# A change to a kernel

A Trainium2 kernel in raw Bass. Each change is traced through the code before it is run; then its result is given, and at the end why.

## The inputs

From the reference program:

~~~python
D_MODEL = 1024
BATCH = 1
SEQ = 256
DEPTH = 2
MEM_LEN = 256
GROUP_WIDTH = D_MODEL // 2
D_MIX = 3 * GROUP_WIDTH
MOBA_HEAD_DIM = 64
MOBA_HEADS = GROUP_WIDTH // MOBA_HEAD_DIM
MOBA_BLOCK = 256
MOBA_TOPK = 3
MOBA_Q_CHUNK = 16
HGRN_HEAD_DIM = 128
HGRN_HEADS = GROUP_WIDTH // HGRN_HEAD_DIM
HGRN_CHUNK = 64
MEM_HEAD_DIM = 128
MEM_HEADS = GROUP_WIDTH // MEM_HEAD_DIM
ROPE_THETA = 500000.0
ROPE_DIM = MOBA_HEAD_DIM // 4
NORM_EPS = 1e-6
IN_COLS = 3 * GROUP_WIDTH + 3 * GROUP_WIDTH + GROUP_WIDTH + D_MIX
CHUNK = 64
RMS_EPS = 1e-6
DN_HEADS = 4
DN_DK = 128
DN_DV = 128
DN_CONV = 4
DN_QKV = 2 * DN_HEADS * DN_DK + DN_HEADS * DN_DV
DN_VAL = DN_HEADS * DN_DV
RET_HEADS = 4
RET_DK = 128
RET_DV = 128
RET_QK = RET_HEADS * RET_DK
RET_VAL = RET_HEADS * RET_DV
ROPE_BASE = 10000.0
GN_EPS = 1e-5
POOL_WINDOWS = (2, 4, 8, 16)
POOL_GROUPS = 4
POOL_GROUP = 128
POOL_WIDTH = POOL_GROUPS * POOL_GROUP
N_BRANCH = 3
D_FF = -(-8 * D_MODEL // (3 * 256)) * 256
def setup_inputs(seed=0):
    out = dict(first_inputs(seed))
    for name, value in second_inputs(seed + 1).items():
        if name != "x":
            out[name + "_2"] = value
    return out
def setup_inputs(seed=0):
    import zlib
    import numpy as np
    out = dict(_drawn_inputs(seed))
    spreads = {}
    factors = {'moba_q_norm': 8.0,
     'moba_k_norm': 8.0,
     'hgrn_o_norm': 3.495,
     'mem_norm_g': 8.0,
     'mem_q_norm': 8.0,
     'mem_k_norm': 8.0,
     'hgrn_lb_logits': 3.122,
     'dn_out_norm_2': 3.759,
     'ret_out_norm_2': 3.28}
    for name, (base, spread) in spreads.items():
        noise = np.random.default_rng([zlib.crc32(name.encode()), seed]).standard_normal(out[name].shape)
        drawn = base * np.exp(spread * noise) if base else spread * noise
        out[name] = __import__('jax').numpy.asarray(drawn.astype(out[name].dtype))
    for name, factor in factors.items():
        out[name] = (out[name] * factor).astype(out[name].dtype)
    return out
~~~

## The kernel

This version passes the check below. Parts that the changes do not touch are left out, as marked.

~~~python
import numpy as np
import concourse.bass as bass
from concourse import mybir
from contextlib import ExitStack
P = 128
S = 256
TT = S // P
D = 1024
KD = D // P
DEPTH = 2
G = D // 2
MEM = 256
F32_COLS = 512
NH_A, DH_A = 8, 64
# ... lines 15 to 20 left out
SLOTS = 4
POOL_WINDOWS = (2, 4, 8, 16)
LEVELS = (1, 2, 4, 8, 16, 32, 64)
NEG = -1.0e30
# ... lines 25 to 45 left out
    late = np.where(upper.T, 0.0, NEG)
# ... lines 47 to 106 left out
GROUPS = [(f"A{l}.{g}", k) for l in range(DEPTH) for g, k in GROUPS_1] + [(f"B{l}.{g}", k) for l in range(DEPTH) for g, k in GROUPS_2]
GROUP_NO = {g: n for n, (g, _) in enumerate(GROUPS)}
# ... lines 109 to 117 left out
        for k0 in range(0, k, UNIT_K):
# ... lines 119 to 124 left out
UNITS = weight_units()
# ... lines 126 to 137 left out
def parts_until(u):
    return sum(1 for v, _, _ in PARTS if v <= u)
def k_ends(group):
    if group in SPLIT_A and group[3] == "O":
        return 8, 3
    return 0, GROUPS[GROUP_NO[group]][1] - 1
def last_unit(group):
    return max(u for u, (g, _, _) in enumerate(UNITS) if g == GROUP_NO[group])
def first_unit(group):
    return min(u for u, (g, _, _) in enumerate(UNITS) if g == GROUP_NO[group])
def mixer_program(nc, w, out):
# ... lines 149 to 154 left out
    with ctx:
        def sb(name, shape, dt=F):
# ... lines 157 to 172 left out
        small = sb("small", [P, 512])
# ... lines 174 to 188 left out
        def region(at, *shape):
            n = int(np.prod(shape))
            assert at + n <= ARENA
            v = arena[:, at:at + n]
            if len(shape) == 1:
                return v
            names = "abcd"[:len(shape)]
            return v.rearrange(f"p ({' '.join(names)}) -> p {' '.join(names)}",
                               **{c: s for c, s in zip(names[:-1], shape[:-1])})
# ... lines 198 to 227 left out
        b_x, b_c, b_e = take(3072), take(3072), take(3072)
        b_ml, b_kb, b_kt, b_wt, b_ss, b_vn, b_qd, b_eg = (take(1024), take(1024), take(512), take(512), take(512),
                                                          take(1024), take(512), take(512))
        b_rst, b_gr, b_gm, b_mh = take(1536), take(512), take(1024), take(1024)
        b_tmp, b_mx, b_gd, b_pw, b_gf = take(1024), take(1024), take(128), take(512), take(1024)
        assert at <= ARENA, at
        xT3, cT3, e3 = region(b_x, 12, S), region(b_c, 12, S), region(b_e, 12, S)
        kT, qT, kbT = (region(b_x + 1024 * i, TT, NH, P) for i in range(3))
        decT, mT, atT = (region(b_c + 1024 * i, TT, NH, P) for i in range(3))
        inv, invT, yl = (region(b_e + 1024 * i, TT, NH, P) for i in range(3))
        gbc = region(b_ml, 8, P)
        decay = region(R2["G3"], TT, NH, P)
        ml, kb = region(b_ml, TT, NH, P), region(b_kb, TT, NH, P)
        ktl, wT_, ss_ = region(b_kt, NH, P), region(b_wt, NH, P), region(b_ss, NH, P)
# ... lines 242 to 248 stand in the diff
        sg = region(b_tmp, 2, 2, S)
        def part(name, at, *shape):
            assert at + int(np.prod(shape)) <= ARENA
            return nc.alloc_sbuf_tensor_at(name, [P, *shape], FR, offset=arena_byte + 4 * at)
        wt_rest = nc.alloc_sbuf_tensor_at("wt_rest", [P, SLOTS, UNIT_K, F32_COLS], FR, offset=wt_byte)
        wt_hi = [part(f"wt_hi{i}", [b_x + 2048, b_c + 1024, b_ml, b_kt][i], UNIT_K, F32_COLS) for i in range(SLOTS)]
        mix_hi = [part(f"mix_hi{i}", [b_rst, b_gm][i], UNIT_K, F32_COLS) for i in range(MIX_HI)]
# ... lines 256 to 270 left out
        mres = region(R2["Q"], TT, D)
# ... lines 272 to 280 left out
        gp = ctx.enter_context(nc.psum_tensor("gp", [P, 4, F32_COLS], F))
        mp = ctx.enter_context(nc.psum_tensor("mp", [P, 4, F32_COLS], F))
        loaded = {n: sem("loaded_" + n) for n in ("ident", "const", "const2", "rows", "rows_b", "x", "mem", "gain1", "early", "late", "ba")}
        w_loaded = [sem(f"w_loaded{i}") for i in range(SLOTS)]
        w_used = sem("w_used")
        group_read = [sem(f"group_read{i}") for i in range(2)]
# ... lines 287 to 294 left out
        def sig(name):
            if name not in named:
                named[name] = sem(name)
            return named[name]
# ... lines 299 to 308 left out
        def group_bank(group, t):
            return gp[:, 2 * (GROUP_NO[group] % 2) + t]
        def summed(group):
            return w_used, halves_until(last_unit(group))
# ... lines 313 to 399 left out
        def _(sp):
# ... lines 401 to 404 left out
            for u in range(len(UNITS)):
# ... lines 406 to 415 left out
                for dst, src in unit_loads(u):
                    sp.dma_start(dst, src).then_inc(w_loaded[u % SLOTS], 16)
            for t in range(TT):
                sp.wait_ge(sig("x_tile"), 2 * (3 * DEPTH) - TT + t + 1)
# ... lines 420 to 422 left out
        def _(pe):
# ... lines 424 to 432 left out
            def end(ins):
                ins.then_inc(step_done, 1)
            def transposes(step, tiles, *waits):
                begin(step, *waits)
                for j, tile in enumerate(tiles):
                    last = nc.tensor.transpose(bank(step)[:, P * j:P * j + P], tile, ident)
                end(last)
            def split_part(n, t_range, rows=None):
                u, k1, nk = PARTS[n]
                g, k0, _ = UNITS[u]
# ... lines 443 to 446 left out
                if group in BY_COLUMN:
                    h_hi, h_rest = columns_of(group)
                    for k in range(k1, k1 + nk):
                        for c in range(4):
                            o = group_bank(group, c // 2)[:, S * (c % 2):S * (c % 2) + S]
                            for i, (a, b) in enumerate(((hi, h_hi), (hi, h_rest), (rest, h_hi))):
                                last = nc.tensor.matmul(o, a[:, k, P * c:P * c + P], b[:, :, k0 + k, :],
                                                        start=(k0 + k == 0 and c % 2 == 0 and i == 0),
                                                        stop=(k0 + k == KD - 1 and i == 2), skip_group_check=True)
                else:
                    for t in t_range:
                        for k in range(k1, k1 + nk):
                            kk = k0 + k
                            s_hi, s_rest = rows_of(group, kk, t)
                            for i, (a, b) in enumerate(((s_hi, hi), (s_hi, rest), (s_rest, hi))):
                                last = nc.tensor.matmul(group_bank(group, t), a, b[:, k, :],
                                                        start=(kk == k_first and i == 0), stop=(kk == k_last and i == 2))
                return last
            def split_units(group, count, halfway=None):
                for _ in range(count):
                    u = state["unit"]
                    g, k0, _ = UNITS[u]
                    assert GROUPS[g][0] == group
                    state["unit"] += 1
                    if k0 == k_ends(group)[0] and g >= 2:
                        pe.wait_ge(group_read[g % 2], g // 2)
                    for n in range(parts_until(u - 1), parts_until(u)):
# ... lines 474 to 480 stand in the diff
                    for u in range(first, first + count):
# ... lines 482 to 493 stand in the diff
                for i in (2 * t, 2 * t + 1):
                    transposes(f"{prefix}{i}", [xs2[:, t, (4 * (i % 2) + j) * P:(4 * (i % 2) + j + 1) * P] for j in range(4)],
                               (sig("x_normed"), 2 * n + t + 1))
            def tile_taken(prefix, t):
                for i in (2 * t, 2 * t + 1):
# ... lines 499 to 505 stand in the diff
                    transposes(names(i), [src[:, t, (4 * q + j) * P:(4 * q + j + 1) * P] for j in range(4)],
                               (sig("x_normed"), 2 * n + t + 1))
            pe.wait_ge(loaded["ident"], 16)
            pe.wait_ge(loaded["rows"], 16 * 6)
            begin("colA")
            end(nc.tensor.transpose(bank("colA")[:, 0:COL_A_ROWS], small[0:COL_A_ROWS, 0:P], ident[0:COL_A_ROWS, 0:COL_A_ROWS]))
            for i in range(4):
                t, q = divmod(i, 2)
                transposes(f"memT{i}", [region(a_S, TT, D)[:, t, (4 * q + j) * P:(4 * q + j + 1) * P] for j in range(4)],
# ... lines 515 to 517 left out
            for l in range(DEPTH):
# ... lines 519 to 529 left out
                def hg_level(n):
                    src_q, src_k = (qs, ks) if n == 0 else (qmul[n % 2], kmul[n % 2])
                    for t in (range(TT) if n < 8 else (1,)):
                        begin(s(f"hg{n}_{t}"), (sig("hg_factors"), 9 * l + n + 1))
                        kt = t if n < 8 else 0
                        for h in range(NH):
                            last = nc.tensor.matmul(bank(s(f"hg{n}_{t}"))[:, P * h:P * h + P], src_k[:, h, kt * P:kt * P + P],
# ... lines 537 to 544 left out
                def mem_scores():
                    for h in range(NH):
                        begin(s(f"ms{h}"), read_out(s("kmT0")), read_out(s("kmT1")), read_out(s("qmT0")), read_out(s("qmT1")))
                        for t in range(TT):
                            last = nc.tensor.matmul(bank(s(f"ms{h}"), TT, MEM)[:, t, :].rearrange("p (a b) -> p a b", a=TT),
# ... lines 550 to 554 left out
                def mem_values():
                    for t in range(TT):
                        begin(s(f"om{t}"), *[read_out(s(f"mpt{h}")) for h in range(4)])
                        pe.wait_ge(group_read[GROUP_NO[s("VM")] % 2], GROUP_NO[s("VM")] // 2 + 1)
# ... lines 559 to 577 left out
                def attn_values():
                    for t in range(TT):
                        begin(s(f"oa{t}"), *[read_out(s(f"pt{h}")) for h in range(4, 8)])
                        pe.wait_ge(group_read[GROUP_NO[s("VA")] % 2], GROUP_NO[s("VA")] // 2 + 1)
# ... lines 582 to 590 left out
                def y_taken(j):
                    for t in range(TT):
                        pe.wait_ge(*read_out(s(f"yT{2 * j + t}")))
# ... lines 594 to 623 left out
                y_taken(1)
                split_units(s("O0"), 1)
                attn_values()
                split_units(s("O1"), 1)
                y_transposes(0)
                if l + 1 < DEPTH:
                    split_units(s("O1"), 1)
                    y_taken(0)
# ... lines 632 to 638 stand in the diff
                    n = GROUP_NO[s(g)]
                    return group_read[n % 2], n // 2 + 1
                rows_first(s("xT"), DEPTH + 2 * l)
                begin(s("ba"), (sig("ba_split"), 1))
                for t in range(TT):
                    for k in range(KD):
                        for i, h_part in enumerate((mix_hT_hi, mix_hT_rest)):
                            last = nc.tensor.matmul(bank(s("ba"))[:, 16 * t:16 * t + 16], h_part[:, t, k, :], w_ba_parts[:, l, k, :],
# ... lines 647 to 653 left out
                for t in range(TT):
                    begin(s(f"gb{t}"), (sig("gates_ready"), l + 1))
                    for h in range(NH):
                        last = nc.tensor.matmul(bank(s(f"gb{t}"))[:, P * h:P * h + P], gbc[:, NH * t + h, :], upper, start=True, stop=True)
# ... lines 658 to 671 left out
                for n, v in (("mm", kbT), ("at", qT)):
                    for t in range(TT):
                        begin(s(f"{n}{t}"), *[read_out(s(f"{m}{t}")) for m in ("kT", "qT", "kbT")])
                        for h in range(NH):
                            last = nc.tensor.matmul(bank(s(f"{n}{t}"))[:, P * h:P * h + P], kT[:, t, h, :], v[:, t, h, :], start=True, stop=True)
                        end(last)
                split_units(s("DZ"), 1)
                def quad(step, lhs, rhs, *waits):
                    begin(step, *waits)
                    for h in range(NH):
                        last = nc.tensor.matmul(bank(step)[:, P * h:P * h + P], lhs(h), rhs(h), start=True, stop=True)
# ... lines 683 to 702 left out
                                nc.tensor.matmul(o, rst[:, 1, h, :], reg("B", "RV")[:, 0, P * h:P * h + P], start=True, stop=False)
                            last = nc.tensor.matmul(o, (rst[:, 0, h, :], rst_late[:, h, :])[t], reg("B", "RV")[:, t, P * h:P * h + P],
                                                    start=(t == 0), stop=True)
# ... lines 706 to 750 left out
                last = len(LEVELS) - 1
# ... lines 752 to 759 left out
                for h in range(NH):
                    nc.tensor.matmul(bank(s("vn1"))[:, P * h:P * h + P], invT[:, 1, h, :], vb[:, 1, h, :], start=True, stop=False)
                    last = nc.tensor.matmul(bank(s("vn1"))[:, P * h:P * h + P], wT_[:, h, :], ss_[:, h, :], start=False, stop=True)
# ... lines 763 to 768 left out
                for h in range(NH):
                    nc.tensor.matmul(bank(s("do1"))[:, P * h:P * h + P], qd[:, h, :], ss_[:, h, :], start=True, stop=False)
                    last = nc.tensor.matmul(bank(s("do1"))[:, P * h:P * h + P], atT[:, 1, h, :], vn[:, 1, h, :], start=False, stop=True)
# ... lines 772 to 774 left out
                for t in range(TT):
                    transposes(s(f"oT_d{t}"), [reg("B", "Q")[:, t, P * q:P * q + P] for q in range(4)], (sig("dn_out"), l + 1))
                split_units(s("G1"), 1)
                def sum_transposes(j):
                    for t in range(TT):
                        transposes(s(f"yT{2 * j + t}"), [reg("B", f"G{2 + j}")[:, t, P * q:P * q + P] for q in range(4)],
                                   (sig("mix_sum"), 2 * l + j + 1))
# ... lines 782 to 796 stand in the diff
                    split_units(s(f"F{BY_ROW}"), 1)
                for j in range(BY_ROW + 1, FF_G):
                    split_units(s(f"F{j}"), 2)
                for j in range(BY_ROW):
                    pe.wait_ge(*read_out(s(f"fh{j}")))
                for c in range(-(-KF // UNIT_K)):
                    if 2 * c >= BY_ROW:
# ... lines 804 to 810 stand in the diff
            chain = [0]
            def a(ins):
                chain[0] += 1
                ins.then_inc(a_chain, 1)
                act.wait_ge(a_chain, chain[0])
            def move(name, func=ACT.Copy, dst=None):
                act.wait_ge(*summed(name))
                dst = reg(name[0], name[3:]) if dst is None else dst
                nc.scalar.activation(dst, group_banks(name), func).then_inc(group_read[GROUP_NO[name] % 2], 1)
            def move_memory(name):
                act.wait_ge(*summed(name))
                for t in range(TT):
                    ins = nc.scalar.activation(reg("A", name[3:])[:, t], group_bank(name, t), ACT.Copy, scale=small[:, 504 + t:505 + t])
                ins.then_inc(group_read[GROUP_NO[name] % 2], 1)
            rounded = [0]
            def round_weights(count):
                while rounded[0] < count:
                    u, k, nk = PARTS[rounded[0]]
                    act.wait_ge(w_loaded[u % SLOTS], unit_value[u])
                    i = mixer_index(u)
                    if u == last_unit(f"A{DEPTH - 1}.O1"):
                        act.wait_ge(*summed(f"A{DEPTH - 1}.Z0"))
                    elif GROUPS[UNITS[u][0]][0] in SPLIT_A:
                        n = first_index(u)
                        if n in (24, 25):
                            act.wait_ge(*computed(f"A{GROUPS[UNITS[u][0]][0][1]}.hg8_1"))
                        elif n > 25 or (u > n and n < 2):
                            act.wait_ge(*part_used(u - 4, k))
                        elif u >= 2:
                            act.wait_ge(*part_used(u - 2, k))
                    elif i is not None and i >= MIX_HI:
                        mixer = MIX_UNITS[int(GROUPS[UNITS[u][0]][0][1])]
                        if i < 2 * MIX_HI:
                            act.wait_ge(w_used, halves_until(mixer[0] - 1))
                        else:
                            act.wait_ge(*part_used(mixer[i - 2 * MIX_HI if i < 3 * MIX_HI else i - MIX_HI], k))
                    nc.scalar.activation(rounded_part(u)[:, k:k + nk, :], wt[:, u % SLOTS, k:k + nk, :], ACT.Copy)\
                        .then_inc(w_rounded, 1)
                    rounded[0] += 1
            def x_square(n, t, junk):
                if n > 0:
                    act.wait_ge(sig("x_tile"), 2 * (n - 1) + t + 1)
                nc.scalar.activation(junk, x[:, t, :], ACT.Square, accum_out=small[:, 360 + t:361 + t]).then_inc(sig("x_sq"), 1)
            for name, src in (("norm_g", "norm_g"), ("mem_norm_g", "mem_norm_g"), ("mix_pre", "mix_pre_norm_2"),
                              ("ffn_pre", "ffn_pre_norm_2"), ("lb", "hgrn_lb_logits"), ("pool_scale", "pool_scale_2")):
                r0, k = COL_A[name]
                act.dma_start(small[r0:r0 + DEPTH * k, 0:P], w[src].rearrange("l (k p) -> (l k) p", p=P)).then_inc(loaded["rows"], 16)
            act.dma_start(small[0:TAP_ROWS, P:2 * P], w["dn_conv_2"].rearrange("l w (k p) -> (l w k) p", p=P)).then_inc(loaded["rows_b"], 16)
            for name, src in (("ret_g", "ret_out_norm_2"), ("do_g", "dn_out_norm_2"), ("mq_g", "mem_q_norm"), ("mk_g", "mem_k_norm"),
                              ("ho_g", "hgrn_o_norm")):
                r0, k = COL_B[name]
                act.dma_start(small[r0:r0 + DEPTH * k, P:2 * P], w[src].rearrange("l (k p) -> (l k) p", p=P)).then_inc(loaded["rows_b"], 16)
# ... lines 863 to 876 left out
            for l in range(DEPTH):
                s = lambda n: f"A{l}.{n}"
                def round_until(i):
                    round_weights(parts_until(first_unit(s("KM")) + i))
# ... lines 881 to 996 left out
                for t in range(TT):
                    act.wait_ge(*computed(s(f"hgo{t}")))
                    nc.scalar.activation(region(a_B, TT, G)[:, t], bank(s(f"hgo{t}")), ACT.Square).then_inc(sig("ho_squared"), 1)
# ... lines 1000 to 1025 left out
            def h_round(prefix, gain, t, dst):
                for i in (2 * t, 2 * t + 1):
                    st = f"{prefix}{i}"
                    act.wait_ge(*computed(st))
                    for k in range(4):
                        ins = nc.scalar.activation(dst[:, t, 4 * (i % 2) + k, :], bank(st, 4, P)[:, k, :], ACT.Copy,
                                                   scale=gain[:, 4 * (i % 2) + k:4 * (i % 2) + k + 1])
                    ins.then_inc(sig("h_rounded"), 1)
            for l in range(DEPTH):
                s = lambda n: f"B{l}.{n}"
                def next_rows(t, n, upcoming, rows_out):
                    if t == 1 and upcoming:
# ... lines 1038 to 1053 stand in the diff
                        next_rows(t, DEPTH, next_units("B0.RQ"), lambda t: h_round("B0.xT", col("mix_pre", 0), t, mix_hT_hi))
                def round_until(i):
                    round_weights(parts_until(MIX_UNITS[l][0] + i))
                def evacuate(step, dst, src, scale=1.0):
                    act.wait_ge(*computed(s(step)))
# ... lines 1059 to 1064 stand in the diff
                act.wait_ge(sig("ba_in"), l + 1)
                nc.scalar.activation(small[:, 16:24], small[:, 24:32], ACT.Sigmoid).then_inc(sig("beta_ready"), 1)
                a(nc.scalar.activation(small[:, 40:48], small[:, 32:40], ACT.Exp, scale=-1.0))
                a(nc.scalar.activation(small[:, 48:52], a_log[:, l], ACT.Exp))
                nc.scalar.activation(small[:, 40:48], small[:, 40:48], ACT.Ln, bias=1.0).then_inc(sig("gate_parts"), 1)
                round_until(6)
# ... lines 1071 to 1073 left out
                for j, g in enumerate("QKV"):
                    round_until(2 * j + 7)
                    act.wait_ge(*summed(s(g)))
# ... lines 1077 to 1090 left out
                for j, g in enumerate("QKV"):
                    for t in range(TT):
                        evacuate(f"bT{j}{t}", reg("B", g)[:, t, :], bank(s(f"bT{j}{t}")))
                    if j == 1:
                        act.wait_ge(*read_out(s("bT11")))
                        nc.scalar.activation(sq2, region(R2["Q"], 2048), ACT.Square).then_inc(sig("qk_squared"), 1)
# ... lines 1097 to 1104 left out
                for n, g in enumerate(("DZ", "G2", "G3", "G4", "G5", "G0", None)):
# ... lines 1106 to 1111 left out
                    if n == 0:
                        act.wait_ge(*taken(s("RG")))
                        nc.scalar.activation(region(b_x, TT, G), reg("B", "RG"), ACT.Sigmoid).then_inc(sig("out_sig"), 1)
                        act.wait_ge(*taken(s("DZ")))
                        nc.scalar.activation(region(b_x + 1024, TT, G), reg("B", "DZ"), ACT.Sigmoid).then_inc(sig("out_sig"), 1)
# ... lines 1117 to 1125 left out
                    if n == 4:
                        for i in range(2):
                            act.wait_ge(*computed(s(f"py{i}")))
                            for q in range(2):
                                ins = nc.scalar.activation(po_hi[:, 2 * i + q, :], bank(s(f"py{i}"), 2, S)[:, q, :], ACT.Copy,
                                                           scale=col("pool_scale", l)[:, 2 * i + q:2 * i + q + 1])
                            ins.then_inc(sig("po_rounded"), 1)
                def round_retention(t):
                    act.wait_ge(*computed(s(f"oT_r{t}")))
                    for q in range(4):
# ... lines 1136 to 1141 stand in the diff
                round_retention(1)
                evacuate("vn1", vn[:, 1], bank(s("vn1"), NH, P))
                round_until(32)
                for t in range(TT):
                    evacuate(f"do{t}", reg("B", "Q")[:, t, :], bank(s(f"do{t}")))
                round_until(34)
# ... lines 1148 to 1150 left out
                move(s("G1"), ACT.Sigmoid)
                round_until(36)
                def round_sum(j):
                    for t in range(TT):
# ... lines 1155 to 1165 stand in the diff
                    round_weights(parts_until(last_unit(s(f"F{j}")) + AHEAD))
                    if j == BY_ROW:
                        for i in range(BY_ROW):
                            act.wait_ge(*computed(s(f"fh{i}")))
# ... lines 1170 to 1172 left out
                    elif j >= BY_ROW + 2:
                        act.wait_ge(sig("hid_split"), (FF_G - BY_ROW) * l + j - BY_ROW - 1)
                    act.wait_ge(*summed(s(f"F{j}")))
# ... lines 1176 to 1184 left out
        def _(dve):
            chain = [0]
            def v(ins):
                chain[0] += 1
                ins.then_inc(v_chain, 1)
                dve.wait_ge(v_chain, chain[0])
            def evac(ins, step):
                ins.then_inc(step_read[STEP_NO[step] % 4], 1)
                dve.wait_ge(*read_out(step))
            def mul(o, i0, i1):
                return nc.vector.tensor_tensor(o, i0, i1, ALU.mult)
            def add(o, i0, i1):
                return nc.vector.tensor_tensor(o, i0, i1, ALU.add)
            def sub(o, i0, i1):
                return nc.vector.tensor_tensor(o, i0, i1, ALU.subtract)
            def ask(src, n, scale, eps, at=0):
                pow_widths.append((at, n))
                nc.vector.tensor_scalar(rs_in[:, at:at + n], src, scale, eps, ALU.mult, ALU.add).then_inc(pow_asked, 1)
                return len(pow_widths), at, n
            def given(asked):
                count, at, n = asked
                dve.wait_ge(pow_given, count)
# ... lines 1207 to 1210 left out
            def weight_rests(count):
                while halved[0] < count:
                    u, k, nk = PARTS[halved[0]]
                    dve.wait_ge(w_rounded, halved[0] + 1)
                    sub(wt_rest[:, u % SLOTS, k:k + nk, :], wt[:, u % SLOTS, k:k + nk, :], rounded_part(u)[:, k:k + nk, :].bitcast(F))\
                        .then_inc(w_split, 1)
                    halved[0] += 1
# ... lines 1218 to 1259 left out
            ins.then_inc(sig("mem_gain"), 1)
            weight_rests(parts_until(1))
            def rotation_angles():
                dve.wait_ge(loaded["ident"], 16)
                dve.wait_ge(loaded["gain1"], 16 * (1 + 4 * DEPTH))
# ... lines 1265 to 1276 left out
                nc.vector.tensor_scalar(co, co, float(np.pi / 2), None, ALU.add).then_inc(sig("angles"), 1)
            def zeros():
                dve.wait_ge(sig("rot_ready"), 1)
                v(copy(rot[:, :, 2:4, :], rot[:, :, 0:2, :]))
                dve.wait_ge(loaded["const"], 16 * 2)
                dve.wait_ge(loaded["ba"], 16 * DEPTH)
# ... lines 1283 to 1287 left out
            def norm_tile(n, t, dst):
                dve.wait_ge(sig("x_sq"), 2 * n + t + 1)
                r = rstd(small[:, 360 + t:361 + t], 1, 1.0 / D, 1e-6)
                nc.vector.tensor_scalar(dst[:, t], x[:, t], r[:, 0:1], None, ALU.mult).then_inc(sig("x_normed"), 1)
            rows_split = [0]
            def h_rest(prefix, gain, t, hi, rest):
                for i in (2 * t, 2 * t + 1):
# ... lines 1295 to 1297 left out
                    for k in range(4):
                        c = 4 * (i % 2) + k
                        ins = nc.vector.scalar_tensor_tensor(rest[:, t, c, :], bank(st, 4, P)[:, k, :], gain[:, c:c + 1],
                                                             hi[:, t, c, :].bitcast(F), ALU.mult, ALU.subtract)
                    evac(ins, st)
            def next_rows(t, n, upcoming, rows_out):
                if t == 1 and upcoming:
# ... lines 1305 to 1312 stand in the diff
                    mul(mem_s[:, t], mem_hat[:, t], col("mem_norm_g", l)[:, :, None].to_broadcast([P, KD, P])).then_inc(sig("mem_gained"), 1)
            def memory_rests():
                for t in range(TT):
                    dve.wait_ge(sig("mem_rounded"), 4 + t + 1)
                    sub(mem_rest[:, t], mem_s[:, t], mem_hi[:, t].bitcast(F)).then_inc(sig("mem_scaled"), TT)
            for l in range(DEPTH):
# ... lines 1319 to 1531 left out
                def add_half(t, j):
                    xt = x[:, t, G * j:G * j + G]
                    return add(xt, xt, group_bank(s(f"O{j}"), t))
                if l + 1 < DEPTH:
                    dve.wait_ge(*summed(s("O0")))
                    add_half(0, 0)
                    add_half(1, 0).then_inc(group_read[GROUP_NO[s("O0")] % 2], 1)
                    rests_until(30)
                    dve.wait_ge(*summed(s("O1")))
                    for t in range(TT):
                        add_half(t, 1).then_inc(sig("x_tile"), 1)
                    dve.wait_ge(sig("x_tile"), 2 * (l + 1))
                    nc.vector.memset(small[:, 476:477], 0.0).then_inc(group_read[GROUP_NO[s("O1")] % 2], 1)
                    rests_until(31)
                    for t in range(TT):
                        norm_tile(l + 1, t, xs)
# ... lines 1548 to 1555 stand in the diff
                            for j in range(2):
                                nc.vector.memset(small[:, 476 + j:477 + j], 0.0).then_inc(group_read[j], 1)
                        next_rows(t, DEPTH, next_units("B0.RQ"), lambda t: h_rest("B0.xT", col("mix_pre", 0), t, mix_hT_hi, mix_hT_rest))
            for l in range(DEPTH):
                s = lambda n: f"B{l}.{n}"
                def group_in(g):
# ... lines 1562 to 1583 stand in the diff
                taps = cols[:, COL_A_ROWS + 48 * l:COL_A_ROWS + 48 * (l + 1)].rearrange("p (w k) -> p w k", w=4)
                def convolve(j):
                    dve.wait_ge(*group_in("QKV"[j]))
                    for d in (1, 2, 3):
                        if d > 1:
                            v(ins)
                        for k in range(4 * j, 4 * j + 4):
                            ins = nc.vector.scalar_tensor_tensor(cT3[:, k, d:], xT3[:, k, 0:S - d], taps[:, 3 - d, k:k + 1], cT3[:, k, d:],
                                                                 ALU.mult, ALU.add)
                    ins.then_inc(sig("conv_in"), 1)
# ... lines 1594 to 1611 left out
                copy(gbc, gates[:, :, None].to_broadcast([P, 8, P])).then_inc(sig("gates_ready"), 1)
# ... lines 1613 to 1672 left out
                for n in range(len(LEVELS)):
# ... lines 1674 to 1726 left out
                    if n == 5:
                        r = rstd(small[:, 436:444], 8, 1.0 / P, 1e-5)
                        v(mul(ro, ro, over(r, 8, P)))
                        mul(reg("B", "RQ"), reg("B", "RQ"), reg("B", "RG")).then_inc(sig("ret_out"), 1)
                def gate_pool(j):
                    n = s(f"BP{j}")
                    dve.wait_ge(*summed(n))
                    dve.wait_ge(*group_in(f"G{2 + j}"))
                    gt = reg("B", f"G{2 + j}")
                    mul(gt, gt, group_banks(n)).then_inc(group_read[GROUP_NO[n] % 2], 1)
                def add_branch(b, g0, j):
                    n = s(f"{b}{j}")
                    dve.wait_ge(*group_in(f"G{g0 + j}"))
                    dve.wait_ge(*summed(n))
                    gt = reg("B", f"G{g0 + j}")
                    mul(gt, gt, group_banks(n)).then_inc(group_read[GROUP_NO[n] % 2], 1)
                    dve.wait_ge(*taken(n))
                    acc = reg("B", f"G{2 + j}")
                    return add(acc, acc, gt)
                def sum_rests(j):
                    for t in range(TT):
                        st = s(f"yT{2 * j + t}")
                        dve.wait_ge(sig("sum_rounded"), 4 * l + 2 * j + t + 1)
                        evac(sub(sum_rest[j][:, t], bank(st, 4, P), sum_hi[j][:, t].bitcast(F)), st)
                gate_pool(0)
                rests_until(30)
                for t in range(TT):
                    st = s(f"oT_r{t}")
                    dve.wait_ge(sig("ret_rounded"), 2 * l + t + 1)
                    for q in range(4):
                        ins = nc.vector.scalar_tensor_tensor(ret_rest[:, t, q, :], bank(st, 4, P)[:, q, :], col_b("ret_g", l)[:, q:q + 1],
# ... lines 1758 to 1772 left out
                mul(reg("B", "Q"), reg("B", "Q"), reg("B", "DZ")).then_inc(sig("dn_out"), 1)
                rests_until(33)
                for t in range(TT):
                    st = s(f"oT_d{t}")
                    dve.wait_ge(sig("dn_rounded"), 2 * l + t + 1)
                    evac(nc.vector.scalar_tensor_tensor(dn_rest[:, t], bank(st, 4, P), col_b("do_g", l), dn_hi[:, t].bitcast(F),
                                                        ALU.mult, ALU.subtract), st)
                rests_until(35)
# ... lines 1781 to 1790 stand in the diff
                for j in range(FF_G):
                    n = s(f"F{j}")
                    weight_rests(parts_until(last_unit(n) + AHEAD))
                    if j == BY_ROW:
# ... lines 1795 to 1803 left out
                    mul(sg[:, j % 2], sg[:, j % 2], up).then_inc(group_read[GROUP_NO[n] % 2], 1)
# ... lines 1805 to 1835 left out
~~~

## The check

Each version is built for the chip and then run in the instruction-level simulator with its race detector on. The run must end, and the outputs must be finite and agree with the reference within bounds. A version can fail by a data race, a semaphore race, a deadlock, NaN or inf, wrong values, a read of memory that it has not written, or a refusal by the build. The simulator fills memory that was never written with NaN and refuses most reads of bytes that still belong to an earlier tile.

## Change 1, to the kernel above

~~~diff
--- before.py
+++ after.py
@@ -242,7 +242,7 @@
         vn, qd, eg = region(b_vn, TT, NH, P), region(b_qd, NH, P), region(b_eg, NH, P)
         rst, rst_late = region(R2["K"], 2, NH, P), region(R2["Q"], NH, P)
         mx, t8 = region(R2["Q"], 4, S), region(R2["RK"], 8, P)
-        g_mp, g_fp = region(b_gm, D), region(b_gf, D)
+        g_mp, g_fp = region(b_e + 2048, D), region(b_gf, D)
         pw = region(b_pw, 4, P)
         xs2 = region(b_e, TT, D)
         sq2 = region(b_e, 2048)
@@ -474,7 +474,7 @@
                         if halfway is not None and n > parts_until(u - 1):
                             halfway()
                         split_part(n, range(TT)).then_inc(w_used, 1)
-            def split_tail(count, between={}, signal=True):
+            def split_tail(count, between={}, signal=True, banks_of=None):
                 first = state["unit"]
                 state["unit"] += count
                 for t in range(TT):
@@ -482,12 +482,19 @@
                         g, k0, _ = UNITS[u]
                         if (t, u - first) in between:
                             between[t, u - first]()
-                        if t == 0 and k0 == k_ends(GROUPS[g][0])[0]:
-                            pe.wait_ge(group_read[g % 2], g // 2)
+                        if k0 == k_ends(GROUPS[g][0])[0]:
+                            if banks_of is not None and t == 0:
+                                pe.wait_ge(*banks_of(g))
+                            elif t == 0 or banks_of is not None:
+                                pe.wait_ge(group_read[g % 2], g // 2)
                         for n in range(parts_until(u - 1), parts_until(u)):
+                            if (t, u - first, "halfway") in between and n > parts_until(u - 1):
+                                between[t, u - first, "halfway"]()
                             last = split_part(n, (t,))
                             if t == TT - 1:
                                 last.then_inc(w_used, 1)
+                        if t == 0 and signal and GROUPS[g][0][3:] in ("M0", "O0") and u == last_unit(GROUPS[g][0]):
+                            last.then_inc(sig("first_half"), 1)
                     if t == 0 and signal:
                         last.then_inc(sig("first_tile"), 1)
             def tile_transposes(prefix, n, t):
@@ -499,7 +506,11 @@
                     pe.wait_ge(*read_out(f"{prefix}{i}"))
             def rows_first(prefix, n):
                 tile_taken(prefix, 0)
-                split_tail(SLOTS, {(0, 3): lambda: tile_transposes(prefix, n, 1), (1, 0): lambda: tile_taken(prefix, 1)}, signal=False)
+                def banks_of(g):
+                    if n == DEPTH:
+                        return sig("x_tile"), 2 * (n - 1) + 1
+                    return sig("tile0_read"), 2 * (n - DEPTH - 1) + 1 + g - GROUP_NO[GROUPS[UNITS[state["unit"] - SLOTS][0]][0]]
+                split_tail(SLOTS, {(0, 3): lambda: tile_transposes(prefix, n, 1), (1, 0): lambda: tile_taken(prefix, 1)}, signal=False, banks_of=banks_of)
             def x_transposes(names, src, n):
                 for i in range(4):
                     t, q = divmod(i, 2)
@@ -632,7 +643,7 @@
                     split_units(s("O0"), 1)
                     split_units(s("O1"), 1)
                 else:
-                    split_tail(3, {(0, 1): lambda: y_taken(0), (1, 2): lambda: tile_transposes("B0.xT", DEPTH, 0)})
+                    split_tail(3, {(0, 1): lambda: y_taken(0), (1, 1, "halfway"): lambda: tile_transposes("B0.xT", DEPTH, 0)})
             for l in range(DEPTH):
                 s = lambda n: f"B{l}.{n}"
                 def group_in(g):
@@ -782,15 +793,13 @@
                 def sums_taken(j):
                     for t in range(TT):
                         pe.wait_ge(*read_out(s(f"yT{2 * j + t}")))
-                def second_sums():
-                    sum_transposes(1)
-                    sums_taken(1)
                 for t in range(TT):
                     pe.wait_ge(*read_out(s(f"oT_d{t}")))
                 branch("BD0")
                 split_units(s("BD1"), 1, halfway=lambda: sum_transposes(0))
                 sums_taken(0)
-                split_tail(SLOTS, {(0, 2): second_sums, (1, 3): lambda: tile_transposes(s("fT"), DEPTH + 2 * l + 1, 0)})
+                split_tail(SLOTS, {(0, 1): lambda: sum_transposes(1), (0, 2): lambda: sums_taken(1),
+                                   (1, 2, "halfway"): lambda: tile_transposes(s("fT"), DEPTH + 2 * l + 1, 0)})
                 rows_first(s("fT"), DEPTH + 2 * l + 1)
                 for j in range(BY_ROW):
                     transposes(s(f"fh{j}"), [sg[:, j, t, P * c:P * c + P] for c in range(2) for t in range(TT)], group_in(f"F{j}"))
@@ -804,7 +813,7 @@
                         pe.wait_ge(sig("hid_split"), (FF_G - BY_ROW) * l + min(2 * (c + 1), FF_G) - BY_ROW)
                     split_units(s("E0"), 1)
                 split_units(s("E1"), -(-KF // UNIT_K) - SLOTS)
-                split_tail(SLOTS, {(1, 3): lambda: tile_transposes(f"B{l + 1}.xT", DEPTH + 2 * l + 2, 0)} if l + 1 < DEPTH else {})
+                split_tail(SLOTS, {(1, 2, "halfway"): lambda: tile_transposes(f"B{l + 1}.xT", DEPTH + 2 * l + 2, 0)} if l + 1 < DEPTH else {})
             assert state["unit"] == len(UNITS) and state["step"] == len(STEPS)
         @block.scalar
         def _(act):
@@ -1038,16 +1047,27 @@
                         round_weights(parts_until(upcoming[1]))
                     if n < 3 * DEPTH:
                         x_square(n, t, xs2[:, t, :])
-                    if upcoming:
-                        round_weights(parts_until(upcoming[0 if t == 0 else 3]))
+                    if upcoming and t == 0:
+                        rows_out(t)
+                        round_weights(parts_until(upcoming[0]))
+                    elif upcoming:
+                        round_weights(parts_until(upcoming[3]))
                         rows_out(t)
                 def result(names, n, upcoming=(), rows_out=None):
-                    for t in range(TT):
+                    def square(t, j):
+                        nc.scalar.activation(xs2[:, t, G * j:G * j + G], group_bank(names[j], t), ACT.Square,
+                                             accum_out=small[:, 364 + 2 * j + t:365 + 2 * j + t]).then_inc(sig("res_sq"), 1)
+                    whole = names[0][3] == "E"
+                    act.wait_ge(*(summed(names[0]) if whole else (sig("first_half"), l + 2)))
+                    square(0, 0)
+                    if whole:
+                        square(1, 0)
+                    for t in range(TT):
+                        if t == 1 and not whole:
+                            act.wait_ge(*summed(names[0]))
+                            square(1, 0)
                         act.wait_ge(*((sig("first_tile"), 2 + 2 * l + (n - DEPTH) % 2) if t == 0 else summed(names[1])))
-                        for j in range(2):
-                            ins = nc.scalar.activation(xs2[:, t, G * j:G * j + G], group_bank(names[j], t), ACT.Square,
-                                                       accum_out=small[:, 364 + 2 * j + t:365 + 2 * j + t])
-                        ins.then_inc(sig("res_sq"), 1)
+                        square(t, 1)
                         next_rows(t, n + 1, upcoming, rows_out)
                 if l == 0:
                     for t in range(TT):
@@ -1059,6 +1079,7 @@
                     nc.scalar.activation(dst, src, ACT.Copy, scale=scale).then_inc(step_read[STEP_NO[s(step)] % 4], 1)
                 taps = cols[:, COL_A_ROWS + 48 * l:COL_A_ROWS + 48 * (l + 1)].rearrange("p (w k) -> p w k", w=4)
                 act.dma_start(pw, w["pool_w_2"][l].rearrange("g c d -> c g d")).then_inc(loaded["early"], 16)
+                act.dma_start(g_fp, w["ffn_post_norm_2"][l:l + 1].to_broadcast([P, D])).then_inc(loaded["late"], 16)
                 for i, g in enumerate(("RQ", "RK")):
                     round_until(4 + i)
                     move(s(g))
@@ -1136,6 +1157,7 @@
                         ins = nc.scalar.activation(ret_hi[:, t, q, :], bank(s(f"oT_r{t}"), 4, P)[:, q, :], ACT.Copy, scale=col_b("ret_g", l)[:, q:q + 1])
                     ins.then_inc(sig("ret_rounded"), 1)
                 evacuate("u0", vn[:, 0], bank(s("u0"), NH, P))
+                act.dma_start(g_mp, w["mix_post_norm_2"][l:l + 1].to_broadcast([P, D])).then_inc(loaded["late"], 16)
                 evacuate("wT", wT_, bank(s("wT"), NH, P), scale=-1.0)
                 round_retention(0)
                 evacuate("st", ss_, bank(s("st"), NH, P))
@@ -1155,11 +1177,9 @@
                         act.wait_ge(*computed(s(f"yT{2 * j + t}")))
                         nc.scalar.activation(sum_hi[j][:, t], bank(s(f"yT{2 * j + t}"), 4, P), ACT.Copy).then_inc(sig("sum_rounded"), 1)
                 round_sum(0)
-                round_until(37)
-                for dst, src in ((g_mp, w["mix_post_norm_2"][l:l + 1]), (g_fp, w["ffn_post_norm_2"][l:l + 1])):
-                    act.dma_start(dst, src.to_broadcast([P, dst.shape[1]])).then_inc(loaded["late"], 16)
+                round_until(38)
+                round_sum(1)
                 round_until(39)
-                round_sum(1)
                 result((s("M0"), s("M1")), DEPTH + 2 * l, next_units(s("F0")),
                        lambda t: h_round(s("fT"), col("ffn_pre", l), t, hT_hi))
                 for j in range(FF_G):
@@ -1305,8 +1325,11 @@
                     weight_rests(parts_until(upcoming[1]))
                 if n < 3 * DEPTH:
                     norm_tile(n, t, xs2)
-                if upcoming:
-                    weight_rests(parts_until(upcoming[0 if t == 0 else 3]))
+                if upcoming and t == 0:
+                    rows_out(t)
+                    weight_rests(parts_until(upcoming[0]))
+                elif upcoming:
+                    weight_rests(parts_until(upcoming[3]))
                     rows_out(t)
             def scale_memory(l):
                 for t in range(TT):
@@ -1548,8 +1571,9 @@
                     v(nc.vector.memset(region(a_km, 2048), 0.0))
                 else:
                     for t in range(TT):
+                        dve.wait_ge(*((sig("first_half"), 1) if t == 0 else summed(s("O0"))))
+                        add_half(t, 0)
                         dve.wait_ge(*((sig("first_tile"), 1) if t == 0 else summed(s("O1"))))
-                        add_half(t, 0)
                         add_half(t, 1).then_inc(sig("x_tile"), 1)
                         if t == TT - 1:
                             dve.wait_ge(sig("x_tile"), 2 * (l + 1))
@@ -1562,22 +1586,33 @@
                     n = GROUP_NO[s(g)]
                     return group_read[n % 2], n // 2 + 1
                 def add_result(names, gain, n, upcoming=(), rows_out=None):
-                    for t in range(TT):
-                        dve.wait_ge(sig("res_sq"), 2 * (n - DEPTH) + t + 1)
+                    border = n - DEPTH
+                    whole = names[0][3] == "E"
+                    def gained(t, j):
+                        mul(mres[:, t, G * j:G * j + G], group_bank(names[j], t), gain[:, G * j:G * j + G])\
+                            .then_inc(*((sig("tile0_read"), 1) if t == 0 else (group_read[GROUP_NO[names[j]] % 2], 1)))
+                    dve.wait_ge(*(summed(names[0]) if whole else (sig("first_half"), l + 2)))
+                    gained(0, 0)
+                    if whole:
+                        gained(1, 0)
+                    for t in range(TT):
+                        if t == 1 and not whole:
+                            dve.wait_ge(*summed(names[0]))
+                            gained(1, 0)
+                        dve.wait_ge(*((sig("first_tile"), 2 + 2 * l + border % 2) if t == 0 else summed(names[1])))
+                        gained(t, 1)
+                        dve.wait_ge(sig("res_sq"), 4 * border + (4 if t == 1 else 3 if whole else 2))
                         v(add(small[:, 420:421], small[:, 364 + t:365 + t], small[:, 366 + t:367 + t]))
                         asked = ask(small[:, 420:421], 1, 1.0 / D, 1e-6)
                         if t == 1 and upcoming:
                             weight_rests(parts_until(upcoming[1]) - 1)
                         r = given(asked)
-                        for j in range(2):
-                            ins = nc.vector.scalar_tensor_tensor(mres[:, t, G * j:G * j + G], group_bank(names[j], t), r[:, 0:1],
-                                                                 gain[:, G * j:G * j + G], ALU.mult, ALU.mult)
-                            if t == TT - 1:
-                                ins.then_inc(group_read[GROUP_NO[names[j]] % 2], 1)
+                        if t == 0:
+                            dve.wait_ge(sig("tile0_read"), 2 * border + 2)
+                        else:
+                            for j in range(2):
                                 dve.wait_ge(*taken(names[j]))
-                            else:
-                                v(ins)
-                        add(x[:, t], x[:, t], mres[:, t]).then_inc(sig("x_tile"), 1)
+                        nc.vector.scalar_tensor_tensor(x[:, t], mres[:, t], r[:, 0:1], x[:, t], ALU.mult, ALU.add).then_inc(sig("x_tile"), 1)
                         next_rows(t, n + 1, upcoming, rows_out)
                 def rests_until(i):
                     weight_rests(parts_until(MIX_UNITS[l][0] + i))
@@ -1781,10 +1816,10 @@
                 add_branch("BD", 0, 0).then_inc(sig("mix_sum"), 1)
                 rests_until(36)
                 sum_rests(0)
+                add_branch("BD", 0, 1).then_inc(sig("mix_sum"), 1)
                 rests_until(37)
-                add_branch("BD", 0, 1).then_inc(sig("mix_sum"), 1)
+                sum_rests(1)
                 rests_until(39)
-                sum_rests(1)
                 dve.wait_ge(loaded["late"], 16 * 2 * (l + 1))
                 add_result((s("M0"), s("M1")), g_mp, DEPTH + 2 * l, next_units(s("F0")),
                            lambda t: h_rest(s("fT"), col("ffn_pre", l), t, hT_hi, hT_rest))
~~~

### Trace

1. The hunks in order.
- `g_mp` moves from `b_gm` to `b_e + 2048`, 1024 words.
- `split_tail` gains `banks_of`, "halfway" hooks and an increment of `first_half`.
- `rows_first` passes `banks_of`, which waits on `x_tile` or `tile0_read`.
- In the A1 tail, transposes move from (1,2) to (1,1,"halfway"). The M tail splits `second_sums` into (0,1) and (0,2); its transposes go to (1,2,"halfway"), as do those of the E tail.
- ACT: `rows_out(0)` comes before the rounding of `upcoming[0]`; `result` issues four squares, each incrementing `res_sq`; the `g_fp` and `g_mp` DMAs move earlier; the roundings around `round_sum(1)` move.
- DVE: the same `next_rows` swap; `add_half(t, 0)` waits separately; `add_result` uses `gained`, then one `scalar_tensor_tensor` into `x`; the BD1 branch moves ahead of `rests_until(37)`.

2. Space of `g_mp`. `b_e` holds 3072 words, so `b_e + 2048` fits exactly. `xs2` and `sq2` take words 0 to 2047 and stay disjoint. Among the B-phase names the overlapping ones are `yl` and the top of `e3`. The DMA is issued after `evacuate("u0", ...)`, which waits on `computed(s("u0"))`. `yl` sits beside `inv` and `invT`, and its uses are in omitted lines; if it serves only the inverse, the u0 product follows it on PE. No printed line uses `yl` later. The old `b_gm` lay under `mix_hi[1]`, so the early load needed this new place.

3. Can the `g_fp` DMA of l=1 overwrite gain values still being read? ACT reaches it after `rows_out(1)` of the l=0 E result. `x_square` there waits on `x_tile`, and DVE increments that after `taken(names[j])`, hence after `gained(1,1)`. The read is finished. For l=0 the printed readers of `b_gf` all come later; what aliases it during the A phase is left out, although ACT has by then waited for the B0.xT transposes that follow the A tail on PE.

4. `late`: DVE waits for 32·(l+1). At l=0, both g_fp(0) and g_mp(0) must land for 32. g_fp(1) is issued after ACT waited on x tiles that DVE made after that wait, so it cannot supply the count. Full multiples are used, as the Trainium skill requires of a DMA semaphore.

5. Order of M units. Sum j=1 feeds k 4..7. The old hook at (0,2) made these sums ready only before index 2, so the order is M0 k0, M1 k0, M0 k4, M1 k4. `first_half` therefore falls at index 2 and `first_tile` at index 3, on separate instructions. In the A1 tail O0's last unit is index 1, between two O1 units. `first_half` counts 1 (A1), 2 (B0 M), 3 (B1 M), matching `l + 2`. `first_tile` runs 1, 2, 3, 4, 5, matching `2 + 2 * l + border % 2`.

6. `res_sq`. For M, ACT issues (0,0), (0,1), then (1,0), (1,1): DVE waits for 2 and then 4. For E the order is (0,0), (1,0), (0,1), (1,1): waits 3 and 4. With `4 * border` added these match. Statistic columns are 364+t and 366+t, as written.

7. Does PE overwrite a bank that ACT still reads, now that `gained` releases banks without waiting for `res_sq`? For t=0, `rows_first` begins with `tile_taken(prefix, 0)`; those steps follow `x_normed`, after `x_tile`, after the DVE wait on `res_sq` for both t=0 squares. For t=1, the hook (1,0) calls `tile_taken(prefix, 1)` before the bank wait, behind `res_sq` = 4. ACT's reads are covered in both cases.

8. `tile0_read`. Border 0 gives 1 after `gained(0,0)` and 2 after `gained(0,1)`. PE asks for `2 * (n - DEPTH - 1) + 1 + g - first`: with n=3 that is 1 for F0 and 2 for F1; with n=4, 3 and 4, matching E at border 1. For n=DEPTH the wait is `x_tile` 3, after both A1 halves of tile 0. At t=1 `group_read` applies, incremented by `gained(1,j)` or, after A1, by the two memsets.

9. ACT `square(0, 0)` and DVE `gained(0, 0)` both wait only for `first_half`, and both read `group_bank(M0, 0)`. Formerly DVE waited for `res_sq` first. The removed order matters on silicon: the Trainium skill on PSUM says two engines on one bank and quadrant collide, reads with reads included. Is it a fault in this check? No bytes are written by either, so no value depends on the order; a detector of conflicting accesses needs a writer. Whether the simulator also models simultaneous reads is not shown. This stays the most serious open point. PE writes meanwhile go to M1, or to M0's t=1, which are other 2 KiB banks of `gp`.

10. Cycle check. ACT's `h_round(0)` needs the fT0 and fT1 transposes; PE issues them halfway through index 2 at t=1, needing `x_normed` tile 0, which needs `first_tile` and two squares. M weights are all rounded by 39 beforehand. Thus the wait for tile 0 needs no upcoming F weight. At t=1 ACT rounds `upcoming[1]` before `x_square`, so DVE's `parts_until(upcoming[1]) - 1` is served.

11. Sums. DVE adds BD1 before `rests_until(37)`; PE at (0,1) needs `mix_sum` and, for M1, BD1's `group_read`, both supplied. ACT rounds through 38, then `round_sum(1)`, then 39. The old order rounded 39 while PE was held before index 2, so no rounding there waits on a later unit. `sums_taken(1)` still precedes k 4..7.

12. Halfway hooks need two parts per unit. The BD1 hook already relies on that for full units. E index 2 is k 16..19 of 22, a full unit; the two-k remainder is index 3. The step order is kept. `PARTS` is left out.

13. Reuse. `mres` and `xs2` are now written during E1, after E0. Locations of the hidden operands and `mix_hT_hi` are left out, so no overlap can be asserted. In `add_result`, `mul` reads one PSUM and one SBUF operand, which is legal on VectorE. `mres` is read after the `tile0_read` or `taken` wait.

14. No printed line yields a certain failure. The riskiest new access is the paired ACT and DVE read of M0 tile 0; its later overwrite is closed by `tile_taken`, and its simultaneity harms no bytes in a model without bank arbitration. A bank conflict or an arena overlap is the main way to lose. The forecast is a pass, with a race next.

Verdict before the run: it passes the check (chance of passing: 62 in 100).

### Result

The version failed with a data race.

~~~text
PsumBankConflict: PSUM bank conflict (core 0): Activation READ(gp) and the earlier DVE READ(gp) both use PSUM bank 2, partitions 0-31, and nothing orders them: the earlier instruction is DVE instruction #679 and engine Activation is only synchronized with DVE instructions through #676.
Prior Instruction I-13147 : DVE TensorTensor wait:S[first_half]>=2 out=[dt.float32@arena_set:[[38400, 128], [1, 512]]] in=[dt.float32@gp_set+1024:[[2048, 128], [1, 512]], dt.float32@arena_set+23552:[[38400, 128], [1, 512]]] op=AluOpType.mult  update:S[tile0_read]++1
Current Instruction I-10840 : ACT Activation wait:S[first_half]>=2 out=[dt.float32@arena_set+21504:[[38400, 128], [1, 512]], dt.float32@small_set+364:[[512, 128], [1, 1]]] in=[dt.float32@gp_set+1024:[[2048, 128], [1, 512]], 0, 1, 0] func=ActivationFunctionType.Square  update:S[res_sq]++1
~~~

## Trying a fix

Step 9 found this conflict and left it open: `gained(0, 0)`, I-13147, and `square(0, 0)`, I-10840, both wait only for `first_half>=2` and read PSUM bank 2 unordered. The other three pairs share the slip; each product must wait for its own square's `res_sq` count.

~~~diff
--- before.py
+++ after.py
@@ -1590,4 +1590,5 @@
                     whole = names[0][3] == "E"
                     def gained(t, j):
+                        dve.wait_ge(sig("res_sq"), 4 * border + 1 + (2 * j + t if whole else 2 * t + j))
                         mul(mres[:, t, G * j:G * j + G], group_bank(names[j], t), gain[:, G * j:G * j + G])\
                             .then_inc(*((sig("tile0_read"), 1) if t == 0 else (group_read[GROUP_NO[names[j]] % 2], 1)))
~~~

ACT squares M as (0,0), (0,1), (1,0), (1,1) and E as (0,0), (1,0), (0,1), (1,1); the added counts run 1 to 4 in both orders, matching DVE's. Each release of a bank then follows both readers. No square waits for its own product, so no cycle appears. A second fault may remain: E now writes `mres` and `xs2` tile 1 during E1, and their overlap with hidden operands rests on left-out lines. Chance of passing: 77 in 100.

The patched version passed the check.

The run confirms that the added waits order the paired reads in this check; the patched version was not run on a chip. The patch cures the fault: each product follows the square on its own bank, and the early halves, separate releases and moved DMAs stay. It gives up a product's freedom to run before or beside the square on its own bank. The later `res_sq` wait in `add_result` now repeats the last product's count. The `mres` overlap in the forecast was a guess at left-out lines; the run reported no fault there.

## Why change 1 failed

The version before the change kept the engines apart: `dve.wait_ge(sig("res_sq"), 2 * (n - DEPTH) + t + 1)` stood ahead of each tile's DVE reads, and the change moved that wait behind `gained`. The rule comes from the message and from the Trainium skill on PSUM: two engines on one bank and quadrant need an order, even when both read. By that page, measured on trn2, overlapping reads raise `PSUM_COLLISION` and mostly return wrong data.

The trace in hindsight. Step 9 found the exact pair and then let it go with "a detector of conflicting accesses needs a writer". The page that the step cites counts reads against reads, and "The check" does not limit races to writes. The step's "no value depends on the order" is false on the chip for the same reason: colliding reads mostly return wrong data. Two identical waits, with the `res_sq` wait moved below `gained`, were enough to forecast a failure.

Step 7 holds: it asks only about PE's later overwrite. Step 14's "No printed line yields a certain failure" is false, since the printed waits gave this one. Its "simultaneity harms no bytes" was limited to "a model without bank arbitration"; the simulator does check banks. The counts in steps 6 and 8 hold: the patched version keeps the `res_sq` numbering 1 to 4 and the `tile0_read` counts.

To carry over. When a change moves or removes a wait between instructions of two engines that use the same PSUM bank and quadrant, check that a semaphore still orders them, reads against reads included: two engines released by one PE semaphore, with nothing else to order them, conflict although neither writes.
